# A change to a kernel

A Trainium2 kernel in raw Bass. Each change is traced through the code before it is run; then its result is given, and at the end why.

## The inputs

From the reference program:

~~~python
D_MODEL = 1024
BATCH = 1
SEQ = 256
DEPTH = 1
D_MIX = D_MODEL
ATTN_WIDTH = D_MIX // 2
CONV_WIDTH = D_MIX - ATTN_WIDTH
N_HEADS = 8
HEAD_DIM = ATTN_WIDTH // N_HEADS
CONV_KERNEL = 31
MOBA_BLOCK = 256
MOBA_TOPK = 3
Q_CHUNK = 64
ROPE_THETA = 10000.0
D_FF = -(-8 * D_MODEL // (3 * 256)) * 256
EPS = 1e-6
D_IN = 3 * ATTN_WIDTH + 2 * CONV_WIDTH
DEPTH_2 = 2
CHUNK = 64
Q_BLOCK = 128
N_MIXERS = 2
N_HEADS_2 = 16
HEAD_DIM_2 = 64
D_ATT = N_HEADS_2 * HEAD_DIM_2
SSM_GROUP = 16
D_SSM = D_MODEL
N_GROUPS = D_SSM // SSM_GROUP
STATE = 64
_FF_RAW = -(-8 * D_MODEL // 3)
D_FF_2 = -(-_FF_RAW // 256) * 256
N_FOX = (DEPTH_2 + 1) // 2
N_S5 = DEPTH_2 // 2
DT_MIN = 1e-3
DT_MAX = 1e-1
_drawn_inputs = setup_inputs
def setup_inputs(seed=0):
    out = dict(first_inputs(seed))
    for name, value in second_inputs(seed + 1).items():
        if name != "x":
            out[name + "_2"] = value
    return out
def setup_inputs(seed=0):
    import zlib
    import numpy as np
    out = dict(_drawn_inputs(seed))
    spreads = {}
    factors = {'norm1_g': 3.243,
     'glu_b': 3.31,
     'q_norm_g': 8.0,
     'k_norm_g': 8.0,
     'conv_ln_g': 3.288,
     'conv_ln_b': 3.356,
     'norm2_g': 2.704,
     'fox_q_gain_2': 4.9,
     'fox_k_gain_2': 4.862,
     's5_lam_re_2': 200.0,
     'mix_post_gain_2': 12.055,
     'ffn_pre_gain_2': 7.476,
     'ffn_post_gain_2': 42.208,
     's5_log_dt_2': 54.784,
     's5_lam_im_2': 50.032,
     's5_b_re_2': 64.0,
     's5_b_im_2': 64.0,
     's5_c_re_2': 64.0,
     's5_c_im_2': 64.0}
    for name, (base, spread) in spreads.items():
        noise = np.random.default_rng([zlib.crc32(name.encode()), seed]).standard_normal(out[name].shape)
        drawn = base * np.exp(spread * noise) if base else spread * noise
        out[name] = jnp.asarray(drawn.astype(out[name].dtype))
    for name, factor in factors.items():
        out[name] = (out[name] * factor).astype(out[name].dtype)
    return out
~~~

## The kernel

This version passes the check below. Parts that the changes do not touch are left out, as marked.

~~~python
import math
from contextlib import ExitStack
import numpy as np
import concourse.bass as bass
from concourse import mybir
F32 = mybir.dt.float32
F32R = mybir.dt.float32r
BF16 = mybir.dt.bfloat16
ACT = mybir.ActivationFunctionType
ALU = mybir.AluOpType
AX = mybir.AxisListType
P = 128
TOK = 256
RT = TOK // P
D = 1024
KT = D // P
# ... lines 17 to 22 stand in the diff
H2 = 16
AW = H1 * HD
TAPS = 31
TAPG = 8
WARM = 17
VCOLS = 80
NG = 64
SC = 16
T = 8
NCH = TOK // T
GB = 4
NBLK = NG // GB
UNIT = 2048
RAW = 4
RING = 2
NEG = -3.0e38
NORMS = ("n1", "q", "k", "ln", "f1", "fp", "blk0", "blk1", "blk2", "blk3", "pm0", "f2", "pf0", "s", "pm1", "f3", "pf1")
NORM_COUNTS = {st: 1 if st in ("q", "k", "ln") or st[:3] == "blk" else RT for st in NORMS}
class Program:
# ... lines 42 to 46 left out
    KINDS = {
        "nat_ready": (("n1", "ao", "f1", "fp", "fo", "f2", "s", "f3"), 2),
        "transposed": (("n1", "ao", "f1", "fp", "fo", "f2", "s", "f3"), 8),
        "high_ready": (("n1", "ao", "f1", "fp", "fo", "f2", "s", "yg", "f3"), 8),
        "act_ready": (("n1", "ao", "f1", "fp", "fo", "f2", "s", "yg", "f3"), 8),
        "squares": (("n1", "f1", "fp", "pm0", "f2", "pf0", "s", "pm1", "f3", "pf1"), 2),
        "head_sums": (("q", "k", "ln", "blk0", "blk1", "blk2", "blk3"), 1),
        "var": (NORMS, NORM_COUNTS), "rstd": (NORMS, NORM_COUNTS),
        "first": (("o1", "f1", "o2", "f2", "o3", "f3"), 1),
        "x_ready": (("f1", "fp", "pm0", "pf0", "pm1", "pf1"), 2),
        "normed": (("pm0", "pf0", "pm1", "pf1"), 2),
# ... lines 58 to 63 stand in the diff
        "heads_in": (("a1", "a2"), {"a1": H1, "a2": H2}), "heads_out": (("a1", "a2"), {"a1": H1, "a2": H2}),
    }
    def resolve(self, name):
        stage, _, kind = name.partition("_")
        stages, count = self.KINDS.get(kind, ((), 0))
# ... lines 69 to 71 left out
        if kind in ("transposed", "high_ready", "act_ready"):
            counts["ao"] = KT // 2
        return "all_" + kind, sum(counts[s] for s in stages[:stages.index(stage)])
    def sem(self, name):
        shared, _ = self.resolve(name)
        if shared not in self.sems:
            self.sems[shared] = self.ctx.enter_context(self.nc.semaphore(shared))
        return self.sems[shared]
    def past(self, name, value):
        return self.sem(name), self.resolve(name)[1] + value
    def plan_units(self):
# ... lines 83 to 101 left out
        def ffn(name, wg, wu, wd):
            self.first[name + ".up"] = len(self.units)
            for f in range(FP):
# ... lines 105 to 113 left out
        ffn("f1", io["w_gate"][0], io["w_up"][0], io["w_down"][0])
# ... lines 115 to 119 left out
        ffn("f2", io["ffn_w_gate_2"][0], io["ffn_w_up_2"][0], io["ffn_w_down_2"][0])
# ... lines 121 to 123 left out
        ffn("f3", io["ffn_w_gate_2"][1], io["ffn_w_up_2"][1], io["ffn_w_down_2"][1])
    def place(self):
# ... lines 126 to 130 left out
        def fixed(name, shape, dt):
            nonlocal cur
            t = at(name, shape, dt, cur)
            self.where[name] = cur
            cur += (int(np.prod(shape[1:])) * (2 if dt == BF16 else 4) + 31) // 32 * 32
            return t
# ... lines 137 to 144 stand in the diff
        self.gb = [fixed(f"postgain{i}", [P, D], F32) for i in range(2)]
        self.ident = fixed("ident", [P, P], F32)
        self.ones = fixed("ones", [P, P], F32)
        self.tri = fixed("tri", [P, P], F32)
        self.swap = fixed("swap", [P, P], F32)
        self.identb = fixed("identb", [P, P], BF16)
        self.maskb = fixed("maskb", [P, P], BF16)
        self.vectors = fixed("vectors", [P, VCOLS + TAPS * 4], F32)
        self.vec, self.taps = self.vectors[:, 0:VCOLS], self.vectors[:, VCOLS:]
        self.mhalf = fixed("mhalf", [P, 16], F32)
        self.halfpi = fixed("halfpi", [P, 1], F32)
        self.zero1 = fixed("zero1", [P, 1], F32)
        self.ss = fixed("ss", [P, 16], F32)
        self.rdiag = fixed("rdiag", [P, RT, P], F32)
        self.rs = fixed("rs", [P, 16], F32)
        self.cosT = fixed("cosT", [P, NG], F32)
        self.sinT = fixed("sinT", [P, NG], F32)
        self.magT = fixed("magT", [P, NG], F32)
        self.qkg = fixed("qkg", [P, 4, HD], F32)
        self.nmax, self.rsum, self.rinv = (fixed(n, [P, RT, H2], F32) for n in ("nmax", "rsum", "rinv"))
        R0 = cur
        class Pen:
            def __init__(s, base, top=end):
                s.cur, s.top = base, top
            def __call__(s, name, shape, dt=F32):
                t = at(name, shape, dt, s.cur)
                self.where[name] = s.cur
                s.cur += (int(np.prod(shape[1:])) * (2 if dt == BF16 else 4) + 31) // 32 * 32
# ... lines 173 to 185 left out
        self.rtb = pen("rtb", [P, 2, GB, T, SC])
        self.ob = pen("ob", [P, 2, GB, T + 1, SC])
        self.otmp = pen("otmp", [P, GB, T + 1, SC])
        self.rsb = pen("rsb", [P, 2, GB, P])
        self.ksb = pen("ksb", [P, 2, 2 * P])
# ... lines 191 to 221 left out
        self.sg = pen("sg", [P, 2 * TOK])
        self.prod = pen("prod", [P, 2 * TOK])
# ... lines 224 to 250 left out
        self.W = at("Wst", [P, NG, NCH], F32, self.where["actL"])
        self.Ur = at("Ur", [P, 16, T, SC], F32, self.where["actL"])
        self.Vc = at("Vc", [P, 16, P], F32, self.where["actL"])
        self.Ysb = at("Ysb", [P, T, 16, SC], F32, self.where["CT"])
        self.ctmp1 = at("ctmp1", [P, NG, 16], F32, self.where["Uall"])
        self.ctmp2 = at("ctmp2", [P, NG, 16], F32, self.where["Uall"] + 4096)
        self.ps = ctx.enter_context(nc.psum_tensor("ps", [P, 8, 512], F32))
        dr = lambda n, s: nc.dram_tensor(n, s, F32, kind="Internal").ap()
        self.Rd, self.Od = dr("R_dram", [P, NG, P]), dr("O_dram", [P, NG, P])
        self.Kd = dr("K_dram", [P, NBLK, 2 * P])
# ... lines 261 to 263 left out
        self.hi_done, self.lo_done, self.used = s("hi_done"), s("lo_done"), s("unit_used")
    def load_unit(self, sp, n0, view, it=0):
        n = n0 + 4 * it
        if n0 >= RAW:
            sp.wait_ge(self.lo_done, n - RAW + 1)
        k = view.shape[1]
        dst = self.wraw[:, n0 % RAW, :].rearrange("p (k c) -> p k c", k=k)
        sp.dma_start(dst, view).then_inc(self.landed[n0 % RAW], 16)
    def split_high(self, act, n0, it=0):
        n = n0 + 4 * it
        act.wait_ge(self.landed[n0 % RAW], 16 * (n0 // RAW + 1) + 16 * it)
        if n0 >= RING:
            act.wait_ge(self.used, n - RING + 1)
        act.activation(self.whi[:, n0 % RING, :], self.wraw[:, n0 % RAW, :], ACT.Copy).then_inc(self.hi_done, 1)
    def split_low(self, dve, n0, it=0):
        n = n0 + 4 * it
        dve.wait_ge(self.hi_done, n + 1)
        dve.tensor_tensor(self.wlo[:, n0 % RING, :], self.wraw[:, n0 % RAW, :],
                          self.whi[:, n0 % RING, :].bitcast(F32), ALU.subtract).then_inc(self.lo_done, 1)
    def mm_features(self, pe, n0, bank, it=0, ready=None, order=range(KT)):
        pe.wait_ge(self.lo_done, n0 + 4 * it + 1)
        s = n0 % RING
        for f in range(2):
            out = self.ps[:, bank, f * TOK:(f + 1) * TOK]
            for i, k in enumerate(order):
                if ready is not None and f == 0:
                    pe.wait_ge(*self.past(ready, i + 1))
                c = k * 256 + f * P
                wh, wl = self.whi[:, s, c:c + P], self.wlo[:, s, c:c + P]
                pe.matmul(out, wh, self.actH[:, k, :], start=(i == 0), stop=False)
# ... lines 294 to 299 stand in the diff
        s = n0 % RING
        ka = 4 * half + k
        if ready is not None:
            pe.wait_ge(*self.past(ready, ka + 1))
        wh, wl = self.whi[:, s, k * 512:(k + 1) * 512], self.wlo[:, s, k * 512:(k + 1) * 512]
        for r in range(RT):
            out = self.ps[:, banks[r], :]
            xh, xl = self.actH[:, ka, r * P:(r + 1) * P], self.actL[:, ka, r * P:(r + 1) * P]
            pe.matmul(out, xh, wh, start=(ka == 0), stop=False)
            pe.matmul(out, xh, wl, start=False, stop=False)
            last = pe.matmul(out, xl, wh, start=False, stop=(ka == KT - 1))
        if k == 3:
            last.then_inc(self.used, 1)
    def mm_half_k(self, pe, n0, banks, half, ready=None):
        for k in range(4):
            self.mm_quarter(pe, n0, banks, half, k, ready)
    def mm_k_pair(self, pe, n0, base, xh, xl, k0, kn, waits=(), step=1, first=None):
        pe.wait_ge(self.lo_done, n0 + 1)
        s = n0 % RING
        order = [(k, r) for k in range(2) for r in range(RT)] if first is None else \
            [(k, r) for r in range(RT) for k in range(2)]
        for k, r in order:
# ... lines 322 to 325 left out
            w = [[t[:, s, k * 1024 + c * 512:k * 1024 + (c + 1) * 512] for c in range(2)]
                 for t in (self.whi, self.wlo)]
            st, sp_ = k0 + k == 0, k0 + k == kn - 1
            for c in range(2):
                pe.matmul(self.ps[:, base + 2 * r + c, :], h, w[0][c], start=st, stop=False)
            for c in range(2):
                pe.matmul(self.ps[:, base + 2 * r + c, :], h, w[1][c], start=False, stop=False)
            for c in range(2):
                last = pe.matmul(self.ps[:, base + 2 * r + c, :], l, w[0][c], start=False, stop=sp_)
            if first is not None and (k, r) == (1, 0):
                last.then_inc(self.sem(first), 1)
        last.then_inc(self.used, 1)
    def tp_spot(self, kt, banks):
        b, h = banks[kt % len(banks)], kt // len(banks)
        return self.ps[:, b, h * TOK:(h + 1) * TOK]
    def keep_warm(self, pe, bank, count=WARM):
        for _ in range(count):
            pe.matmul(self.ps[:, bank, :].rearrange("p (a b) -> p a b", a=4), self.identb[:],
                      self.identb[:].unsqueeze(1).to_broadcast([P, 4, P]), start=True, stop=True)
    def pe_turn(self, pe, st, banks, n=KT, scaled=True):
        def one(kt, r):
            out = self.tp_spot(kt, banks)[:, r * P:(r + 1) * P]
            cols = slice(kt * P, (kt + 1) * P)
            if scaled:
                return pe.matmul(out, self.x[:, r, cols], self.rdiag[:, r, :], start=True, stop=True)
            return pe.transpose(out, self.nat[:, r, cols], self.ident[:])
        early = len(banks) if scaled else 0
        for r in range(RT):
            pe.wait_ge(*self.past(st + "_nat_ready", r + 1))
            for kt in range(early):
                last = one(kt, r)
                if r == RT - 1:
                    last.then_inc(self.sem(st + "_transposed"), 1)
        for kt in range(early, n):
            if kt >= len(banks):
                pe.wait_ge(*self.past(st + "_act_ready", kt - len(banks) + 1))
            for r in range(RT):
                last = one(kt, r)
            last.then_inc(self.sem(st + "_transposed"), 1)
    def act_turn(self, act, st, banks, n=KT, gain=None):
        for kt in range(n):
            act.wait_ge(*self.past(st + "_transposed", kt + 1))
            g = 1.0 if gain is None else self.vec[:, gain + kt:gain + kt + 1]
            act.activation(self.actH[:, kt, :], self.tp_spot(kt, banks), ACT.Copy, scale=g)\
               .then_inc(self.sem(st + "_high_ready"), 1)
    def dve_turn(self, dve, st, banks, n=KT, gain=None):
        for kt in range(n):
            dve.wait_ge(*self.past(st + "_high_ready", kt + 1))
            hi = self.actH[:, kt, :].bitcast(F32)
            if gain is None:
                i = dve.tensor_tensor(self.actL[:, kt, :], self.tp_spot(kt, banks), hi, ALU.subtract)
            else:
                i = dve.scalar_tensor_tensor(self.actL[:, kt, :], self.tp_spot(kt, banks),
                                             self.vec[:, gain + kt:gain + kt + 1], hi, ALU.mult, ALU.subtract)
            i.then_inc(self.sem(st + "_act_ready"), 1)
    def act_squares(self, act, st, src, r, *ready):
        act.wait_ge(*ready)
        act.activation(self.nat[:, r, :], src, ACT.Square, accum_out=self.ss[:, r:r + 1])\
           .then_inc(self.sem(st + "_squares"), 1)
    def act_norms(self, act, post, pre, base, first, used):
        for r in range(RT):
            ready = self.past(first, 1) if r == 0 else (self.used, used)
            self.act_squares(act, post, self.acc_row(base, r), r, *ready)
# ... lines 389 to 391 left out
    def pool_rstd(self, pool, st, mean_of, ready, cols=None):
        for i, c in enumerate((slice(0, 1), slice(1, 2)) if cols is None else (slice(0, cols),)):
            rs = self.rs[:, c]
            pool.wait_ge(*self.past(ready, i + 1))
            pool.tensor_scalar(rs, self.ss[:, c], 1.0 / mean_of, EPS, ALU.mult, ALU.add)\
# ... lines 397 to 404 left out
    def acc_row(self, base, r):
        return self.ps[:, base + 2 * r:base + 2 * r + 2, :]
    def dve_postnorm(self, dve, st, base, gain, gain_ready, gain_value):
        dve.wait_ge(*self.past(gain_ready, gain_value))
        g = gain[:].rearrange("p (a b) -> p a b", a=2)
        for r in range(RT):
            dve.wait_ge(*self.past(st + "_squares", r + 1))
            t = self.nat[:, r, :].rearrange("p (a b) -> p a b", a=2)
            dve.tensor_tensor(t, self.acc_row(base, r), g, ALU.mult).then_inc(self.sem(st + "_normed"), 1)
            dve.wait_ge(*self.past(st + "_normed", r + 1))
            dve.wait_ge(*self.past(st + "_rstd", r + 1))
            dve.scalar_tensor_tensor(self.x[:, r, :], self.nat[:, r, :], self.rs[:, r:r + 1], self.x[:, r, :],
                                     ALU.mult, ALU.add).then_inc(self.sem(st + "_x_ready"), 1)
    def ffn_banks(self, a):
        return a, a + 1, (4 if a == 0 else 0)
# ... lines 420 to 437 stand in the diff
        act.activation(dst, self.prod[:].rearrange("p (a b) -> p a b", a=2), ACT.Copy)\
# ... lines 439 to 451 stand in the diff
        lo = self.gL[:, bass.ds(2 * f, 2), :] if f_step else self.gL[:, 2 * f:2 * f + 2, :]
# ... lines 453 to 482 stand in the diff
                          1, :, :, :, P - SC * t:2 * P - SC * t]).then_inc(self.sem("t_expanded"), 16)
# ... lines 484 to 496 stand in the diff
        n = self.first[st + ".down"]
        for i in range(FT // 2 - 1):
            if n + i + 2 < len(self.units):
                self.split_low(dve, n + i + 2)
    def pool_prep(self, pool, b0, it=0, step=0):
        b = b0 + step * it
        half = b0 // 2 + it if step else b0 // 2
        done = self.sem("prep_pool")
        s = b0 % 2
        if b0 > 0:
            pool.wait_ge(*self.past("prep_kmul", b if b0 == 1 else b - 1))
            pool.wait_ge(*self.past(f"prep_stored{s}", 48 * half + 1))
        g = bass.ds(GB * b, GB) if step else slice(GB * b, GB * b + GB)
        def times(out, f, w, n):
            return pool.tensor_tensor(out, f[:, g, :].unsqueeze(3).to_broadcast([P, GB, n, SC]),
                                      w[:, g, :].unsqueeze(2).to_broadcast([P, GB, n, SC]), ALU.mult)
        if b0 > 0:
# ... lines 514 to 518 left out
        pool.tensor_tensor(r, r, t[:, :, 0:T, :], ALU.add).then_inc(done, 1)
# ... lines 520 to 523 left out
        pool.tensor_tensor(o, o, t[:], ALU.add).then_inc(done, 1)
    def pe_prep(self, pe, a, b0, it=0, step=0):
        b = b0 + step * it
        s = b0 % 2
        pe.wait_ge(*self.past("prep_pool", 6 * b + 6))
        if b0 > 0:
# ... lines 530 to 540 stand in the diff
    def act_prep(self, act, a, b0, it=0, step=0):
        b = b0 + step * it
        half = b0 // 2 + it if step else b0 // 2
# ... lines 544 to 553 stand in the diff
        stored = self.sem(f"prep_stored{s}")
        act.dma_start(self.Rd[:, g, :], self.rsb[:, s]).then_inc(stored, 16)
        act.dma_start(self.Kd[:, bass.ds(b, 1) if step else slice(b, b + 1), :], self.ksb[:, s:s + 1])\
           .then_inc(stored, 16)
        act.dma_start(self.Od[:, g, :].rearrange("p g (t c) -> p g t c", c=SC),
                      self.ob[:, s, :, 1:T + 1, :]).then_inc(stored, 16)
    def pe_attention(self, pe, st, heads, qt, kt, v, p, pt, sb, tb, o_at, between=None):
# ... lines 561 to 610 left out
    def dve_attention(self, dve, st, heads, pt, nmax, sb, tb, between=None):
# ... lines 612 to 627 left out
    def pe_heads(self, pe, st, src, heads, ready, value, banks, first_fill):
        pe.wait_ge(*self.past(ready, value))
# ... lines 630 to 640 left out
    def act_heads(self, act, st, dst, heads, banks, first_fill):
        w = dst.shape[0]
        for f in range((heads[1] - heads[0]) // 2):
# ... lines 644 to 646 left out
            act.activation(dst[:, h:h + 2, :], self.ps[0:w, banks[n % 2], :].rearrange("p (h t) -> p h t", h=2),
                           ACT.Copy).then_inc(self.sem(st + "_heads_out"), 1)
class Chain:
    def __init__(self, eng, sem):
        self.eng, self.sem, self.n = eng, sem, 0
# ... lines 652 to 655 left out
    def wait(self, n=None):
        self.eng.wait_ge(self.sem, self.n if n is None else n)
# ... lines 658 to 708 left out
def pool_s5_scalars(m, c, pool):
# ... lines 710 to 727 left out
    tt(s["den"], s["den"], s["m1"], ALU.add).then_inc(m.sem("den"), 1)
# ... lines 729 to 798 left out
N1, N2, MIXPRE, FFNPRE, GLUB, DWB, LNG, LNB, SKIP = 0, 8, 16, 32, 48, 56, 60, 64, 68
# ... lines 800 to 802 left out
def build(nc, io, out):
    with ExitStack() as ctx:
        m = Program(nc, ctx, io)
        sem, ps, first = m.sem, m.ps, m.first
# ... lines 807 to 843 left out
        def _(pool):
# ... lines 845 to 864 left out
            def conv(k0, k1):
                acc = m.cacc[:, 2, :]
                for k in range(k0, k1):
# ... lines 868 to 874 left out
                    else:
                        pool.tensor_tensor(acc, acc, m.ctmp[:], ALU.add).then_inc(sem("conv_pool"), 1)
# ... lines 877 to 889 left out
            for b in range(2):
                pool.memset(m.ksb[:, b, 0:P], 0.0).then_inc(sem(f"prep_stored{b}"), 1)
# ... lines 892 to 925 left out
        def _(pe):
# ... lines 927 to 932 left out
            for name, banks in (("q", (4, 5)), ("k", (6, 7)), ("v", (0, 1))):
                if name == "v":
                    pe.wait_ge(*m.past("glu", 4))
                for h in range(2):
                    m.mm_half_k(pe, first[name] + h, banks, h)
            m.pe_heads(pe, "a1", m.qn[:].rearrange("p r (h d) -> p r h d", d=HD), (0, H1), "q_ready", 2, (2, 3), 0)
            m.keep_warm(pe, 4, 16)
# ... lines 940 to 943 left out
            def conv_and_norm(i):
                h, part = divmod(i, 3)
                if h < 4:
                    for k in range(TAPG * h + 3 * part, min(TAPG * h + 3 * part + 3, TAPG * h + TAPG, TAPS)):
                        if k % TAPG == 0:
                            pe.wait_ge(*m.past("dtaps_ready", h + 1))
                        last = pe.matmul(ps[:, 2, 0:TOK], m.dtaps[:, k % (2 * TAPG), :], m.hpad[:, 3, k:k + TOK],
# ... lines 951 to 953 left out
                elif (h, part) == (6, 0):
                    pe.wait_ge(*m.past("conv_done", 1))
                    pe.wait_ge(*m.past("conv_pool", 1))
                    for j in range(4):
                        last = pe.matmul(ps[:, 3, 0:TOK], m.ones[:], m.cacc[:, j, :], start=(j == 0), stop=(j == 3))
# ... lines 959 to 968 left out
            m.keep_warm(pe, 6, 7)
            m.pe_turn(pe, "ao", (0, 1, 2), n=4, scaled=False)
            n = first["o1"]
            ao = (("ao_act_ready", 1),)
            m.mm_k_pair(pe, n, 4, m.actH, m.actL, 0, KT, ao)
            pe.wait_ge(*m.past("ln_diag", 2))
            pe.matmul(ps[:, 3, 0:TOK], m.ones[:], m.diag[:], start=True, stop=True).then_inc(sem("ln_spread"), 1)
            m.mm_k_pair(pe, n + 1, 4, m.actH, m.actL, 2, KT, (("ao_act_ready", 3),))
            m.mm_k_pair(pe, n + 2, 4, m.actH, m.actL, 4, KT, (("conv_low", 1),))
            m.mm_k_pair(pe, n + 3, 4, m.actH, m.actL, 6, KT, (("conv_low", 3),), first="o1_first")
# ... lines 979 to 988 stand in the diff
                o = ps[0:H2, 3, 0:TOK]
                pe.matmul(o, m.wfH[:, k, :], m.actH[:, k, :], start=(k == 0), stop=False)
                pe.matmul(o, m.wfL[:, k, :], m.actH[:, k, :], start=False, stop=False)
# ... lines 992 to 1005 stand in the diff
                    m.mm_half_k(pe, n + 2 * i + h, banks, h)
                if i == 1:
                    pe.wait_ge(*m.past("logf", 1))
                    lf = m.fl[:, 1]
# ... lines 1010 to 1018 left out
            def others_a(i):
                if i in (8, 16):
                    pe.wait_ge(*m.past("fox_out", 6 + i // 4))
                m.mm_quarter(pe, n + 6 + i // 4, (6, 7), i // 4 % 2, i % 4)
# ... lines 1023 to 1029 left out
            def others_b(i):
# ... lines 1031 to 1038 left out
                m.mm_quarter(pe, n + 12 + i // 4, (4, 5), i // 4 % 2, i % 4)
            m.pe_attention(pe, "a2", (8, 16), m.qt2, m.kt2, m.va, m.p2, m.pt2, (0, 1), (2, 3),
                           lambda r, h: ps[:, 6 + r, (h - 8) * HD:(h - 7) * HD], others_b)
            m.keep_warm(pe, 2, 12)
            m.pe_turn(pe, "fo", (0, 1, 2, 3), scaled=False)
            for i in range(4):
                m.mm_k_pair(pe, first["o2"] + i, 4, m.actH, m.actL, 2 * i, KT,
                            (("fo_act_ready", 2 * i + 1),), first="o2_first" if i == 3 else None)
            m.keep_warm(pe, 3)
# ... lines 1048 to 1085 left out
            def swap(j, src, bank, ready, value, done):
                pe.wait_ge(*m.past(ready, value))
# ... lines 1088 to 1124 left out
        def _(act):
# ... lines 1126 to 1144 left out
            for j in range(4):
                act.wait_ge(m.used, first["u"] + 3 + j // 2)
# ... lines 1147 to 1151 left out
            def head_squares(st, banks, unit, sq):
                act.wait_ge(m.used, unit)
                for r in range(RT):
                    act.activation(sq[:, r, :], ps[:, banks[r], :], ACT.Square).then_inc(sem(st + "_sq"), 1)
# ... lines 1156 to 1172 left out
            act.wait_ge(*m.past("n1_transposed", KT))
# ... lines 1174 to 1180 left out
            for r in range(RT):
                act.wait_ge(m.used, first["v"] + 2)
                act.activation(m.vn[:, r, :], ps[:, r, :], ACT.Copy).then_inc(sem("v_out"), 1)
# ... lines 1184 to 1193 left out
            m.act_turn(act, "ao", (0, 1, 2), n=4)
            act.wait_ge(*m.past("powers", 1))
            for out, src, sign in s5_power_tables(m)[:4]:
                act.activation(out, src, ACT.Copy, scale=sign).then_inc(sem("tables_a"), 1)
# ... lines 1198 to 1200 left out
            def cv_high(j):
                act.wait_ge(*m.past("cv_silu", j + 1))
                act.activation(m.actH[:, 4 + j, :], m.csq[:, j, :], ACT.Copy).then_inc(sem("cv_high"), 1)
            for j in range(4):
                act.activation(m.csq[:, j, :], m.cacc[:, j, :], ACT.Silu, scale=m.vec[:, LNG + j:LNG + j + 1],
# ... lines 1206 to 1211 left out
            for r in range(RT):
                m.act_squares(act, "f1", m.x[:, r, :], r, *m.past("f1_x_ready", r + 1))
            m.act_turn(act, "f1", (0, 1, 2, 3, 6, 7), gain=N2)
            m.split_high(act, 15)
            m.act_ffn(act, "f1", 4, prep=True)
            for r in range(RT):
                m.act_squares(act, "fp", m.x[:, r, :], r, *m.past("fp_x_ready", r + 1))
            for i in range(2):
                act.wait_ge(*m.past(f"prep_stored{i}", 48 * (NBLK // 2) + 1))
            act.dma_start(m.wf[:], io["fox_w_in_2"][0][:, 4 * D:4 * D + H2].rearrange("(k p) c -> p k c", p=P))\
               .then_inc(sem("wf_in"), 16)
# ... lines 1223 to 1229 stand in the diff
            m.split_high(act, first["fox"] + 2)
            act.wait_ge(*m.past("f_abs", 1))
            act.activation(m.fl[:, 2], m.fl[:, 1], ACT.Exp, scale=-1.0).then_inc(sem("f_exp"), 1)
            act.wait_ge(*m.past("f_exp", 1))
            act.activation(m.fl[:, 3], m.fl[:, 2], ACT.Ln, bias=1.0).then_inc(sem("f_ln"), 1)
            n = first["fox"]
            def block_out(i, banks):
                act.wait_ge(m.used, n + 2 * i + 2)
                half = i // 3 if i < 6 else i - 6
                for r in range(RT):
                    b = ps[:, banks[r], :]
                    if i < 6 and i % 3 < 2:
                        t = (m.ka, m.qa)[i % 3]
                        act.activation(t[:, r, 8 * half:8 * half + 8, 0:HD], b.rearrange("p (h d) -> p h d", d=HD),
                                       ACT.Copy).then_inc(sem("fox_out"), 1)
                    else:
                        f, dst = (ACT.Copy, m.va) if i < 6 else (ACT.Sigmoid, m.ga)
                        act.activation(dst[:, r, 512 * half:512 * half + 512], b, f).then_inc(sem("fox_out"), 1)
# ... lines 1248 to 1253 left out
                    for r in range(RT):
                        act.wait_ge(*m.past("fox_out", 2 * i + r + 1))
                        act.activation(m.sq2[:, r, :].rearrange("p (h d) -> p h d", d=HD),
                                       t[:, r, 8 * half:8 * half + 8, 0:HD], ACT.Square)\
                           .then_inc(sem(f"blk{blk}_sq"), 1)
# ... lines 1259 to 1265 stand in the diff
            m.act_heads(act, "a2", m.qt2, (0, 8), (2, 3), 4)
            for h in range(16):
                m.act_attention(act, "a2", h, m.p2, rsum, nmax, (0, 1))
                for j in units_done(h):
                    if j % 2 == 1:
                        block_out(j // 2, (6, 7) if h < 8 else (4, 5))
# ... lines 1272 to 1278 left out
            m.act_turn(act, "fo", (0, 1, 2, 3))
# ... lines 1280 to 1282 left out
            m.act_norms(act, "pm0", "f2", 4, "o2_first", n + 4)
            act.dma_start(m.gb[0][:], io["mix_post_gain_2"][1:2, :].to_broadcast([P, D])).then_inc(sem("gain0_in"), 16)
            m.act_turn(act, "f2", (0, 1, 2, 3, 6, 7), gain=FFNPRE)
            m.split_high(act, n + 5)
            m.act_ffn(act, "f2", 4)
# ... lines 1288 to 1293 left out
            m.act_turn(act, "s", (4, 5, 6, 7, 2, 3), gain=MIXPRE + 8)
            def yo_high(i):
                act.wait_ge(*m.past("gated", i + 1))
                act.activation(m.yoH[:, 2 * i:2 * i + 2, :], m.yoT[:, 2 * i:2 * i + 2, :], ACT.Copy)\
                   .then_inc(sem("yo_high"), 1)
            m.split_high(act, n + 1)
            for i in range(4):
                if i % 2 == 0:
                    act.wait_ge(m.used, n + i + 1)
                    act.activation(m.uT[:, :, :, i, :], ps[:, i, :].rearrange("p (h c t) -> p h t c", h=2, t=T),
                                   ACT.Copy).then_inc(sem("ut_a"), 1)
# ... lines 1305 to 1316 left out
            for b in (0, 2):
                act.wait_ge(*m.past("v_done", b + 1))
                act.activation(m.Vc[:, 4 * b:4 * b + 4, :], ps[:, 4 + b, :].rearrange("p (q s) -> p q s", q=4),
                               ACT.Copy).then_inc(sem("vc_a"), 1)
# ... lines 1321 to 1340 left out
            for i in range(4):
                act.wait_ge(m.used, n + i + 1)
# ... lines 1343 to 1357 left out
        def _(dve):
# ... lines 1359 to 1396 left out
            def head_norms(st, banks, t, ki, unit):
# ... lines 1398 to 1409 left out
                for r in range(RT):
# ... lines 1411 to 1414 left out
                    halves = m.rtmp[:].rearrange("p (h a d) -> p h a d", a=2, d=32)
# ... lines 1416 to 1420 left out
                    dve.tensor_tensor(t[:, r, :], t[:, r, :], m.rtmp2[:], ALU.add).then_inc(sem(st + "_ready"), 1)
# ... lines 1422 to 1432 left out
            def conv_and_norm(h):
# ... lines 1434 to 1440 left out
                if h == 5:
                    dve.wait_ge(*m.past("ln_sum", 1))
                    dve.scalar_tensor_tensor(m.cacc[:], ps[:, 3:4, 0:TOK].to_broadcast([P, 4, TOK]), -1.0 / AW,
                                             m.cacc[:], ALU.mult, ALU.add).then_inc(sem("ln_centred"), 1)
# ... lines 1445 to 1455 left out
            m.dve_turn(dve, "ao", (0, 1, 2), n=4)
# ... lines 1457 to 1464 left out
            dve.tensor_tensor(m.cacc[:], m.cacc[:], ps[:, 3:4, 0:TOK].to_broadcast([P, 4, TOK]), ALU.mult)\
               .then_inc(sem("ln_normed"), 1)
            m.split_low(dve, 12)
            for j in range(4):
                dve.wait_ge(*m.past("cv_high", j + 1))
                dve.tensor_tensor(m.actL[:, 4 + j, :], m.csq[:, j, :], m.actH[:, 4 + j, :].bitcast(F32),
# ... lines 1471 to 1473 left out
            def residual(st, base, first, used):
                for r in range(RT):
                    dve.wait_ge(*(m.past(first, 1) if r == 0 else (m.used, used)))
                    xr = m.x[:, r, :].rearrange("p (a b) -> p a b", a=2)
                    dve.tensor_tensor(xr, xr, m.acc_row(base, r), ALU.add).then_inc(sem(st + "_x_ready"), 1)
            residual("f1", 4, "o1_first", m.first["o1"] + 4)
            m.dve_scale(dve, "f1")
            m.dve_turn(dve, "f1", (0, 1, 2, 3, 6, 7), gain=N2)
            m.split_low(dve, 15)
            m.dve_ffn(dve, "f1", 4)
# ... lines 1484 to 1490 stand in the diff
            dve.wait_ge(*m.past("f_done", 1))
            dve.tensor_copy(m.fT[:], ps[0:H2, 3, 0:TOK]).then_inc(sem("f_out"), 1)
            m.split_low(dve, n + 2)
            dve.wait_ge(*m.past("f_turned", 1))
            dve.wait_ge(*m.past("fb_in", 16))
            c(dve.tensor_tensor(m.fl[:, 0], ps[:, 0, 0:2 * H2].rearrange("p (r h) -> p r h", r=2),
                                m.fb[:].unsqueeze(1).to_broadcast([P, RT, H2]), ALU.add))
# ... lines 1498 to 1582 left out
            for i in range(4):
                if i % 2 == 1:
                    dve.wait_ge(m.used, n + i + 1)
# ... lines 1586 to 1609 left out
            for j in range(4):
# ... lines 1611 to 1615 left out
                dve.tensor_tensor_scan(flat(m.W[:, grp[j], :]), flat(m.D0[:, grp[j], :]), flat(m.V[:, grp[j], :]), 0.0,
                                       ALU.mult, ALU.add).then_inc(sem("scanned"), 1)
# ... lines 1618 to 1708 left out
~~~

## The check

Each version is built for the chip and then run in the instruction-level simulator with its race detector on. The run must end, and the outputs must be finite and agree with the reference within bounds. A version can fail by a data race, a semaphore race, a deadlock, NaN or inf, wrong values, a read of memory that it has not written, or a refusal by the build. The simulator fills memory that was never written with NaN and refuses most reads of bytes that still belong to an earlier tile.

## Change 1, to the kernel above

~~~diff
--- before.py
+++ after.py
@@ -17,6 +17,7 @@
 DFF = 2816
 FT = DFF // P
 FP = FT // 2
+PREP_DOWN = (0, 2, 4, 6, 8, 9)
 EPS = 1e-6
 HD = 64
 H1 = 8
@@ -58,6 +59,8 @@
         "sq": (("q", "k", "blk0", "blk1", "blk2", "blk3"), 2),
         "silu": (("f1", "f2", "f3"), FP), "prod": (("f1", "f2", "f3"), FP),
         "ghigh": (("f1", "f2", "f3"), FP), "glow": (("f1", "f2", "f3"), FP),
+        "ghalf": (("f1", "f2", "f3"), FP), "gsum": (("f1", "f2", "f3"), FP),
+        "uhalf": (("f1", "f2", "f3"), FP), "usum": (("f1", "f2", "f3"), FP),
         "probs": (("a1", "a2"), {"a1": 2 * H1, "a2": 2 * H2}), "max": (("a1", "a2"), {"a1": 2 * H1, "a2": 2 * H2}),
         "scores": (("a1", "a2"), {"a1": H1, "a2": H2}), "turned": (("a1", "a2"), {"a1": H1, "a2": H2}),
         "pt": (("a1", "a2"), {"a1": H1, "a2": H2}), "out": (("a1", "a2"), {"a1": H1, "a2": H2}),
@@ -137,8 +140,9 @@
         self.where = {}
         self.x = fixed("x_res", [P, RT, D], F32)
         self.nat = fixed("nat", [P, RT, D], F32)
-        self.actH = fixed("actH", [P, KT, TOK], F32R)
-        self.actL = fixed("actL", [P, KT, TOK], F32R)
+        self.act = fixed("act", [P, KT, 2, TOK], F32R)
+        self.actH, self.actL = self.act[:, :, 0, :], self.act[:, :, 1, :]
+        self.where["actH"], self.where["actL"] = self.where["act"], self.where["act"] + KT * TOK * 4
         self.wraw = fixed("wraw", [P, RAW, UNIT], F32)
         self.whi = fixed("whi", [P, RING, UNIT], F32R)
         self.wlo = fixed("wlo", [P, RING, UNIT], F32R)
@@ -294,6 +298,24 @@
                 pe.matmul(out, wh, self.actL[:, k, :], start=False, stop=False)
                 last = pe.matmul(out, wl, self.actH[:, k, :], start=False, stop=(i == KT - 1))
         last.then_inc(self.used, 1)
+    def mm_merged(self, pe, n0, bank, it=0, ready=None):
+        pe.wait_ge(self.lo_done, n0 + 4 * it + 1)
+        s = n0 % RING
+        for f in range(2):
+            both, first_half = self.ps[:, bank + f, :], self.ps[:, bank + f, 0:TOK]
+            for k in range(KT):
+                if ready is not None and f == 0:
+                    pe.wait_ge(*self.past(ready, k + 1))
+                c = k * 256 + f * P
+                wh, wl = self.whi[:, s, c:c + P], self.wlo[:, s, c:c + P]
+                x = self.act[:, k].rearrange("p a t -> p (a t)")
+                if k == KT - 1:
+                    pe.matmul(first_half, wl, self.actH[:, k, :], start=False, stop=False)
+                    last = pe.matmul(both, wh, x, start=False, stop=True)
+                else:
+                    pe.matmul(both, wh, x, start=(k == 0), stop=False)
+                    pe.matmul(first_half, wl, self.actH[:, k, :], start=False, stop=False)
+        last.then_inc(self.used, 1)
     def mm_quarter(self, pe, n0, banks, half, k, ready=None):
         if k == 0:
             pe.wait_ge(self.lo_done, n0 + 1)
@@ -420,18 +442,28 @@
     def pe_pair(self, pe, st, n0, a, f0, it=0, f_step=0, ready=None):
         f = f0 + f_step * it
         if f0 > 0:
-            pe.wait_ge(*self.past(st + "_silu", f))
-        self.mm_features(pe, n0, a, it, ready)
+            pe.wait_ge(*self.past(st + "_gsum", f))
+        self.mm_merged(pe, n0, a, it, ready)
         if f0 > 0:
-            pe.wait_ge(*self.past(st + "_prod", f))
-        self.mm_features(pe, n0 + 1, a + 1, it)
+            pe.wait_ge(*self.past(st + "_usum", f))
+        self.mm_merged(pe, n0 + 1, a + 2, it)
+    def halves(self, t):
+        return t[:].rearrange("p (a b) -> p a b", a=2)
     def act_pair(self, act, st, n0, a, f0, it=0, f_step=0):
         f = f0 + f_step * it
         act.wait_ge(self.used, n0 + 4 * it + 1)
         if f0 > 0:
             act.wait_ge(*self.past(st + "_prod", f))
-        act.activation(self.sg[:], self.ps[:, a, :], ACT.Silu).then_inc(self.sem(st + "_silu"), 1)
+        act.activation(self.halves(self.sg), self.ps[:, a:a + 2, TOK:2 * TOK], ACT.Copy)\
+           .then_inc(self.sem(st + "_ghalf"), 1)
         self.split_high(act, n0 + 2, it)
+        act.wait_ge(*self.past(st + "_gsum", f + 1))
+        act.activation(self.sg[:], self.sg[:], ACT.Silu).then_inc(self.sem(st + "_silu"), 1)
+        act.wait_ge(self.used, n0 + 4 * it + 2)
+        if f0 > 0:
+            act.wait_ge(*self.past(st + "_glow", f))
+        act.activation(self.halves(self.prod), self.ps[:, a + 2:a + 4, TOK:2 * TOK], ACT.Copy)\
+           .then_inc(self.sem(st + "_uhalf"), 1)
         self.split_high(act, n0 + 3, it)
         act.wait_ge(*self.past(st + "_prod", f + 1))
         dst = self.gH[:, bass.ds(2 * f, 2), :] if f_step else self.gH[:, 2 * f:2 * f + 2, :]
@@ -439,13 +471,16 @@
            .then_inc(self.sem(st + "_ghigh"), 1)
     def dve_pair(self, dve, st, n0, a, f0, it=0, f_step=0):
         f = f0 + f_step * it
+        dve.wait_ge(*self.past(st + "_ghalf", f + 1))
+        dve.tensor_tensor(self.halves(self.sg), self.ps[:, a:a + 2, 0:TOK], self.halves(self.sg), ALU.add)\
+           .then_inc(self.sem(st + "_gsum"), 1)
         self.split_low(dve, n0 + 2, it)
-        dve.wait_ge(self.used, n0 + 4 * it + 2)
+        dve.wait_ge(*self.past(st + "_uhalf", f + 1))
+        dve.tensor_tensor(self.halves(self.prod), self.ps[:, a + 2:a + 4, 0:TOK], self.halves(self.prod), ALU.add)\
+           .then_inc(self.sem(st + "_usum"), 1)
         dve.wait_ge(*self.past(st + "_silu", f + 1))
-        if f0 > 0:
-            dve.wait_ge(*self.past(st + "_glow", f))
-        dve.tensor_tensor(self.prod[:], self.sg[:], self.ps[:, a + 1, :], ALU.mult)\
-           .then_inc(self.sem(st + "_prod"), 1)
+        dve.wait_ge(*self.past(st + "_usum", f + 1))
+        dve.tensor_tensor(self.prod[:], self.prod[:], self.sg[:], ALU.mult).then_inc(self.sem(st + "_prod"), 1)
         self.split_low(dve, n0 + 3, it)
         dve.wait_ge(*self.past(st + "_ghigh", f + 1))
         hi = self.gH[:, bass.ds(2 * f, 2), :] if f_step else self.gH[:, 2 * f:2 * f + 2, :]
@@ -453,30 +488,36 @@
         dve.tensor_tensor(lo, self.prod[:].rearrange("p (a b) -> p a b", a=2), hi.bitcast(F32), ALU.subtract)\
            .then_inc(self.sem(st + "_glow"), 1)
     def over_pairs(self, eng, one, prep=None):
-        one(0, 0, 0, 0)
-        if prep:
-            prep(0, 0, 0)
-        with eng.Fori(0, (FP - 1) // 2) as it:
+        for f in range(3):
+            one(2 * f, f, 0, 0)
+            if prep and f < 2:
+                prep(f, 0, 0)
+        with eng.Fori(0, (FP - 3) // 2) as it:
             for j in range(2):
-                one(2 + 2 * j, 1 + j, it, 2)
                 if prep:
-                    prep(1 + j, it, 2)
+                    prep(2 + j, it, 2)
+                one(6 + 2 * j, 3 + j, it, 2)
     def pe_ffn(self, pe, st, a, prep=False):
         n = self.first[st + ".up"]
+        base = self.ffn_banks(a)[2]
         act_ready = st + "_act_ready"
         self.over_pairs(pe, lambda dn, f0, it, fs: self.pe_pair(
             pe, st, n + dn, a, f0, it, fs, act_ready if dn == 0 else None),
-            (lambda b0, it, bs: self.pe_prep(pe, a, b0, it, bs)) if prep else None)
+            (lambda b0, it, bs: self.pe_prep(pe, base, b0, it, bs)) if prep else None)
         n = self.first[st + ".down"]
-        base = self.ffn_banks(a)[2]
+        if prep:
+            pe.wait_ge(*self.past("prep_rout", FP - 1))
+            pe.wait_ge(*self.past("prep_kout", FP - 1))
         for i in range(FT // 2):
             if i == 0:
                 pe.wait_ge(*self.past(act_ready, KT))
             pe.wait_ge(*self.past(st + "_glow", i + 1))
             self.mm_k_pair(pe, n + i, base, self.gH, self.gL, 2 * i, FT,
                            first=st + "_first" if i == FT // 2 - 1 else None)
-            if prep and i % 2 == 1:
-                self.pe_prep(pe, a, FP + i // 2)
+            if prep and i in PREP_DOWN:
+                if i == 0:
+                    pe.wait_ge(*self.past(st + "_gsum", FP))
+                self.pe_prep(pe, a, FP - 1 + PREP_DOWN.index(i))
     def expand_kernel(self, act, t):
         act.dma_start(self.Td[SC * t:SC * t + SC].rearrange("c (b i) w -> c b i w", i=GB),
                       self.Kd.rearrange("(i h c) b w -> h c b i w", i=GB, h=2)[
@@ -484,13 +525,13 @@
     def act_ffn(self, act, st, a, prep=False):
         n = self.first[st + ".up"]
         self.over_pairs(act, lambda dn, f0, it, fs: self.act_pair(act, st, n + dn, a, f0, it, fs),
-                        (lambda b0, it, bs: self.act_prep(act, a, b0, it, bs)) if prep else None)
+                        (lambda b0, it, bs: self.act_prep(act, self.ffn_banks(a)[2], b0, it, bs)) if prep else None)
         n = self.first[st + ".down"]
         for i in range(FT // 2):
             if n + i + 2 < len(self.units) and i < FT // 2 - 1:
                 self.split_high(act, n + i + 2)
-            if prep and i % 2 == 1:
-                self.act_prep(act, a, FP + i // 2)
+            if prep and i in PREP_DOWN:
+                self.act_prep(act, a, FP - 1 + PREP_DOWN.index(i))
     def dve_ffn(self, dve, st, a):
         n = self.first[st + ".up"]
         self.over_pairs(dve, lambda dn, f0, it, fs: self.dve_pair(dve, st, n + dn, a, f0, it, fs))
@@ -530,11 +571,11 @@
             pe.wait_ge(*self.past("prep_rout", b))
             pe.wait_ge(*self.past("prep_kout", b))
         for i in range(GB):
-            last = pe.transpose(self.ps[:, a + 2, i * P:(i + 1) * P],
+            last = pe.transpose(self.ps[:, a, i * P:(i + 1) * P],
                                 self.rtb[:, s, i, :, :].rearrange("p t c -> p (t c)"), self.ident[:])
         last.then_inc(self.sem("prep_turned"), 1)
         for i in range(GB):
-            last = pe.matmul(self.ps[32 * i:32 * i + 32, a + 3, 0:P],
+            last = pe.matmul(self.ps[32 * i:32 * i + 32, a + 1, 0:P],
                              self.rtb[:, s, i, T - 2:T, :].rearrange("p t c -> p (t c)"),
                              self.ob[:, s, i, 0:T, :].rearrange("p t c -> p (t c)"), start=True, stop=True)
         last.then_inc(self.sem("prep_kmul"), 1)
@@ -544,10 +585,10 @@
         s = b0 % 2
         act.wait_ge(*self.past("prep_turned", b + 1))
         act.wait_ge(*self.past(f"prep_stored{s}", 48 * half + 1))
-        act.activation(self.rsb[:, s], self.ps[:, a + 2, :].rearrange("p (i c) -> p i c", i=GB), ACT.Copy)\
+        act.activation(self.rsb[:, s], self.ps[:, a, :].rearrange("p (i c) -> p i c", i=GB), ACT.Copy)\
            .then_inc(self.sem("prep_rout"), 1)
         act.wait_ge(*self.past("prep_kmul", b + 1))
-        act.activation(self.ksb[:, s, P:2 * P], self.ps[:, a + 3, 0:P], ACT.Copy)\
+        act.activation(self.ksb[:, s, P:2 * P], self.ps[:, a + 1, 0:P], ACT.Copy)\
            .then_inc(self.sem("prep_kout"), 1)
         act.wait_ge(*self.past("prep_kout", b + 1))
         g = bass.ds(GB * b, GB) if step else slice(GB * b, GB * b + GB)
@@ -979,10 +1020,12 @@
             m.keep_warm(pe, 3, 8)
             m.pe_turn(pe, "f1", (0, 1, 2, 3, 6, 7))
             m.pe_ffn(pe, "f1", 4, prep=True)
-            m.keep_warm(pe, 4)
-            m.pe_turn(pe, "fp", (0, 1, 2, 3, 4, 5))
+            m.keep_warm(pe, 6)
+            m.pe_turn(pe, "fp", (0, 1, 2, 3, 6, 7))
+            pe.wait_ge(*m.past("prep_rout", NBLK))
+            pe.wait_ge(*m.past("prep_kout", NBLK))
             n = first["fox"]
-            m.mm_half_k(pe, n, (6, 7), 0, "fp_act_ready")
+            m.mm_half_k(pe, n, (4, 5), 0, "fp_act_ready")
             pe.wait_ge(*m.past("wf_split", 1))
             for k in range(KT):
                 pe.wait_ge(*m.past("fp_act_ready", k + 1))
@@ -992,14 +1035,14 @@
                 last = pe.matmul(o, m.wfH[:, k, :], m.actL[:, k, :], start=False, stop=(k == KT - 1))
             last.then_inc(sem("f_done"), 1)
             for k in range(4):
-                m.mm_quarter(pe, n + 1, (6, 7), 1, k)
+                m.mm_quarter(pe, n + 1, (4, 5), 1, k)
                 if k == 1:
                     pe.wait_ge(*m.past("f_out", 1))
                     for r in range(RT):
                         last = pe.transpose(ps[:, 0, H2 * r:H2 * r + H2], m.fT[:, r * P:(r + 1) * P],
                                             idn[0:H2, 0:H2])
                     last.then_inc(sem("f_turned"), 1)
-            for i, banks in ((1, (4, 5)), (2, (6, 7))):
+            for i, banks in ((1, (6, 7)), (2, (4, 5))):
                 if i == 2:
                     pe.wait_ge(*m.past("fox_out", 2))
                 for h in range(2):
@@ -1223,7 +1266,7 @@
             act.dma_start(m.fb[:], io["fox_b_f_2"].to_broadcast([P, H2])).then_inc(sem("fb_in"), 16)
             act.dma_start(m.gb[0][:], io["mix_post_gain_2"][0:1, :].to_broadcast([P, D])).then_inc(sem("gain0_in"), 16)
             act.dma_start(m.gb[1][:], io["ffn_post_gain_2"][0:1, :].to_broadcast([P, D])).then_inc(sem("gain1_in"), 16)
-            m.act_turn(act, "fp", (0, 1, 2, 3, 4, 5), gain=MIXPRE)
+            m.act_turn(act, "fp", (0, 1, 2, 3, 6, 7), gain=MIXPRE)
             act.wait_ge(*m.past("wf_in", 16))
             act.activation(m.wfH[:], m.wf[:], ACT.Copy).then_inc(sem("wf_high"), 1)
             m.split_high(act, first["fox"] + 1)
@@ -1259,7 +1302,7 @@
             for i in range(3):
                 if i > 0:
                     m.split_high(act, n + 2 * i + 2)
-                block_out(i, (4, 5) if i == 1 else (6, 7))
+                block_out(i, (6, 7) if i == 1 else (4, 5))
                 m.split_high(act, n + 2 * i + 3)
                 block_squares(i)
             m.act_heads(act, "a2", m.kt2, (0, 8), (2, 3), 0)
@@ -1484,7 +1527,7 @@
             n = first["fox"]
             residual("fp", 0, "f1_first", n)
             m.dve_scale(dve, "fp")
-            m.dve_turn(dve, "fp", (0, 1, 2, 3, 4, 5), gain=MIXPRE)
+            m.dve_turn(dve, "fp", (0, 1, 2, 3, 6, 7), gain=MIXPRE)
             dve.wait_ge(*m.past("wf_high", 1))
             dve.tensor_tensor(m.wfL[:], m.wf[:], m.wfH[:].bitcast(F32), ALU.subtract).then_inc(sem("wf_split"), 1)
             m.split_low(dve, n + 1)
~~~

### Trace

1. The hunks in order.
- `PREP_DOWN = (0, 2, 4, 6, 8, 9)`: six down-phase slots.
- `KINDS` gains `ghalf`, `gsum`, `uhalf`, `usum`, with FP = 11 counts each for f1, f2, f3.
- `actH`/`actL` become interleaved views of one `act` [P, 8, 2, 256]; `where["actL"]` is act + 8192.
- New `mm_merged`, writing banks `bank` and `bank+1`.
- `pe_pair`, `act_pair`, `dve_pair`: gate in a, a+1, up in a+2, a+3; `sg` and `prod` hold partial halves.
- `over_pairs`: three static pairs, then 4 trips.
- `pe_ffn`, `act_ffn`: prep on `base` (0) during up, on a (4) during down.
- `pe_prep`, `act_prep`: banks a and a+1.
- Build: keep_warm on 6, the fp turn on (0,1,2,3,6,7), fox blocks 0 and 2 on (4,5), block 1 on (6,7).

2. Space and views. `act` is 8·2·256·4 = 16384 bytes, the same as the two old tensors. `self.act[:, k]` is [P, 2, 256] and contiguous, so "p a t -> p (a t)" gives 512 columns: one bank of fp32 and a legal moving size. Printed users index `actH[:, k, :]`, which a view permits.

3. Arithmetic of `mm_merged`. At k=0 the matmul of `wh` on `x` has start=True over the whole bank, setting bits in all 512 columns. Then `wl`·`actH` adds into 0:256 with start=False. At k=7 the half matmul goes first and the full one closes with stop=True. Columns 0:256 hold wh·xh + wl·xh and columns 256:512 hold wh·xl. Their sum is the three-term product of `mm_features`. No second start occurs in a bank during its group.

4. Pair counts. Static calls: one(0,0), prep 0, one(2,1), prep 1, one(4,2). Loop it=0: prep 2, pair 3 at unit 6, prep 3, pair 4 at unit 8. it=1: prep 4, pair 5 at unit 6+4=10. it=3: prep 8, pair 9 at unit 18, prep 9, pair 10 at unit 20. Eleven pairs and ten preps result. The down phase gives FP-1+index = 10..15, for 16 = NBLK. In `act_prep`, half = b0//2 + it: b0=3, it=3 gives 4, and b=9 gives 9//2 = 4. Slot parity holds as the step is 2.

5. Is `sg` safe? ACT waits `_prod` f, so the last multiply has read it, then writes the low partial halves and increments `ghalf`. DVE waits `ghalf` f+1, adds PSUM 0:256 in place, and increments `gsum`. ACT waits `gsum` f+1 and applies Silu in place. DVE waits `silu` f+1 before multiplying. Each DVE add has one PSUM input. ACT and DVE touch each gate bank in turn, never together.

6. Is `prod` safe? ACT waits `used` for the up unit and `_glow` f, writes it, and increments `uhalf`. DVE waits that, adds, increments `usum`, and waits its own `usum` f+1 before multiplying, which the Trainium skill's VectorE page requires for a same-engine read-after-write. ACT's high copy waits `prod` f+1; DVE's low subtract waits `ghigh` f+1.

7. PSUM reuse by PE. A gate waits `_gsum` f and an up waits `_usum` f; each implies ACT's earlier half read as well. At f=0 for f1, gate banks 4,5 held o1; the turn needs norms of both rows of x, hence both residual reads. Up banks 6,7 were turn banks; the gate waits `f1_act_ready` up to 8 before the up unit is issued, and that closes it.

8. Could the weight ring deadlock? ACT issues ghalf, then split_high(n0+2), which needs used ≥ n0+1, already met. DVE does gsum before split_low(n0+2), needing only ghalf. ACT's uhalf needs used n0+2; PE's up unit needs lo_done n0+2, given by the previous pair's split_low(n0+3). split_high(n0+3) needs used n0+2 and precedes the wait on `prod`. No cycle.

9. Prep during up uses banks 0 and 1. Prep 0 follows pair 0, whose gate waited all of the turn's readers. Later blocks wait `prep_rout` b and `prep_kout` b. Pool's waits on `prep_kmul` need only earlier blocks. Down writes banks 0..3 after `prep_rout` 10 and `prep_kout` 10, covering blocks 0..9.

10. Prep during down uses banks 4,5. At i=0 PE waits `_gsum` 11, so both readers of the gate banks have finished. ACT at i=0 does split_high(n+2), which needs used n+1, the pair PE issues before prep 10. At i=9 ACT does split_high(n+11), needing used n+10, then act_prep 15; PE issues unit n+9 then prep 15. Prep 15 needs rout 15, from ACT at i=8. Unit n+10 needs lo_done n+11, and that split stands before act_prep 15. No cycle.

11. Handover to fp. keep_warm on bank 6 follows `_glow` 11, which implies `usum` 11. Can the r=0 turn overwrite banks 2,3 before residual row 1 reads them? `residual("fp", 0, ...)` issues both rows before `dve_scale`, and VectorE is strict FIFO. The body of `dve_scale` is left out, so the exact increment of nat_ready is not printed; banks 0..3 in this turn are unaltered. Banks 6,7 are free.

12. Fox blocks. Block 0 in (4,5) is preceded by `prep_rout` 16 and `prep_kout` 16, so block 15's readers are done. Block 1 in (6,7) follows `fp_act_ready` 8. Block 2 in (4,5) waits `fox_out` 2. ACT's `block_out` names the same banks. Afterwards `others_a` writes (6,7): that needs block 1 drained, and q's heads derive from block 1's output. Banks 4,5 now hold block 2, the `va` source. The waits before attention are left out; an attention output matmul consumes `va`, so it needs those copies anyway.

13. Aliases. W, Ur and Vc are 8192 bytes at `where["actL"]`, now rows k=4..7 of both high and low instead of all low rows. After the s projection both are dead together, since every unit reads both through k=7. The yg high writes are the delicate ones: k=4,5 fall within W groups 0..31 and k=6,7 within groups 32..63. The yg lines and W's last readers are left out. Any printed dependence would come through y, built from W, so no fault is shown.

14. f2 and f3. f2's printed calls use a=4 with turn banks (0,1,2,3,6,7), like f1. f3's calls are left out. Bases of the new kinds are 0, 11, 22, matching the eleven increments per stage.

15. Weighing. No printed line gives a race, cycle or wrong sum. The riskiest new access is prep on banks 4,5 in the down phase, closed by `pe.wait_ge(*self.past(st + "_gsum", FP))` and by the NBLK waits before fox. What remains is the unseen overlap of yg high rows with W. The forecast is a pass.

Verdict before the run: it passes the check (chance of passing: 79 in 100).

### Result

The version passed the check. It also gave the right result on a Trainium2 chip.

## Why change 1 passed

A near version failed with a data race:

~~~text
PsumBankConflict: PSUM bank conflict (core 0): PE WRITE(ps) and the earlier Activation READ(ps) both use PSUM bank 4, partitions 0-31, and nothing orders them: the earlier instruction is Activation instruction #282 and engine PE is only synchronized with Activation instructions through #277.
Prior Instruction I-6381 : ACT Activation wait:S[prep_stored1]>=337 out=[dt.float32@rsb_87_set+512:[[1024, 128], [1, 512]]] in=[dt.float32@ps_set+2048:[[4096, 128], [1, 512]], 0, 1, 0] func=ActivationFunctionType.Copy  update:S[prep_rout]++1
[cut]
~~~

From that version to this one (the hunks that bear on the fault; 3 others are left out):

~~~diff
--- before.py
+++ after.py
@@ -1021,8 +1021,10 @@
             m.pe_turn(pe, "f1", (0, 1, 2, 3, 6, 7))
             m.pe_ffn(pe, "f1", 4, prep=True)
-            m.keep_warm(pe, 4)
-            m.pe_turn(pe, "fp", (0, 1, 2, 3, 4, 5))
+            m.keep_warm(pe, 6)
+            m.pe_turn(pe, "fp", (0, 1, 2, 3, 6, 7))
+            pe.wait_ge(*m.past("prep_rout", NBLK))
+            pe.wait_ge(*m.past("prep_kout", NBLK))
             n = first["fox"]
-            m.mm_half_k(pe, n, (6, 7), 0, "fp_act_ready")
+            m.mm_half_k(pe, n, (4, 5), 0, "fp_act_ready")
             pe.wait_ge(*m.past("wf_split", 1))
             for k in range(KT):
@@ -1265,5 +1267,5 @@
             act.dma_start(m.gb[0][:], io["mix_post_gain_2"][0:1, :].to_broadcast([P, D])).then_inc(sem("gain0_in"), 16)
             act.dma_start(m.gb[1][:], io["ffn_post_gain_2"][0:1, :].to_broadcast([P, D])).then_inc(sem("gain1_in"), 16)
-            m.act_turn(act, "fp", (0, 1, 2, 3, 4, 5), gain=MIXPRE)
+            m.act_turn(act, "fp", (0, 1, 2, 3, 6, 7), gain=MIXPRE)
             act.wait_ge(*m.past("wf_in", 16))
             act.activation(m.wfH[:], m.wf[:], ACT.Copy).then_inc(sem("wf_high"), 1)
@@ -1526,5 +1528,5 @@
             residual("fp", 0, "f1_first", n)
             m.dve_scale(dve, "fp")
-            m.dve_turn(dve, "fp", (0, 1, 2, 3, 4, 5), gain=MIXPRE)
+            m.dve_turn(dve, "fp", (0, 1, 2, 3, 6, 7), gain=MIXPRE)
             dve.wait_ge(*m.past("wf_high", 1))
             dve.tensor_tensor(m.wfL[:], m.wf[:], m.wfH[:].bitcast(F32), ALU.subtract).then_inc(sem("wf_split"), 1)
~~~

The weakest place is the end of the down phase. Block 15's prep is issued after down unit i = 9, into banks 4 and 5, and ACT may still be reading them when PE finishes unit i = 10. That last unit waits on `lo_done` for a split that ACT issues before block 15's reads, so it does not cover them.

The near version then ran `m.keep_warm(pe, 4)` with no wait on those reads, and after it a turn on `(0, 1, 2, 3, 4, 5)`, which waits for `fp_nat_ready` before it writes. Its message names an ACT Copy from `ps_set+2048`, which is bank 4, with `prep_stored1` at 337 = 48·7 + 1 and an update of `prep_rout`. That is block 15's `rsb` copy. The PE writer is not named; likely it is `keep_warm`, the first to touch bank 4.

This version warms bank 6 and turns in `(0, 1, 2, 3, 6, 7)`. Banks 6 and 7 are free, because `_glow` 11 implies `_usum` 11. PE returns to banks 4 and 5 only after `pe.wait_ge(*m.past("prep_rout", NBLK))` and the same wait on `prep_kout`. Both increments sit on the reading activations.

The rule, from the message and the Trainium skill's PSUM page, is that two engines' accesses to one bank and quadrant must be ordered.

The trace in hindsight. The forecast was right. Steps 10 and 11 decided it: prep in banks 4 and 5, and `keep_warm` on bank 6; step 15 names the same access. Recounted: eleven pairs, ten preps in the up phase, blocks 10 to 15 in the down phase, aliases of 8192 bytes each. Steps 11, 12 and 13 rested in part on left-out lines: the body of `dve_scale`, the waits before attention, and the yg writes against W's last readers. The simulator pass settles these for the checker only. The chip run gave the right result, but that alone proves no ordering.

To carry over. When scratch work is moved into PSUM banks late in a phase, find the next writer of those banks and check that it waits on the last block's reads; a weight-ring wait issued before those reads does not cover them.
